# A change to a kernel

A Trainium2 kernel in raw Bass. Each change is traced through the code before it is run; then its result is given, and at the end why.

## The inputs

From the reference program:

~~~python
D_MODEL = 1024
BATCH = 1
SEQ = 256
DEPTH = 2
N_EVEN = (DEPTH + 1) // 2
N_ODD = DEPTH // 2
DIFF_HEADS = 4
DIFF_QK_DIM = 64
DIFF_V_DIM = 2 * DIFF_QK_DIM
ATTN_Q_BLOCK = 128
MOBA_HEADS = 4
MOBA_HEAD_DIM = 128
MOBA_BLOCK = 256
MOBA_TOPK = 3
MOBA_Q_CHUNK = 64
DIFF_QK_W = DIFF_HEADS * 2 * DIFF_QK_DIM
DIFF_V_W = DIFF_HEADS * DIFF_V_DIM
MOBA_W = MOBA_HEADS * MOBA_HEAD_DIM
HY_IN_W = 2 * DIFF_QK_W + DIFF_V_W + 3 * MOBA_W
HY_MIX_W = DIFF_V_W + MOBA_W
GLA_HEADS = 4
GLA_K_W = D_MODEL // 2
GLA_V_W = D_MODEL
GLA_DK = GLA_K_W // GLA_HEADS
GLA_DV = GLA_V_W // GLA_HEADS
GLA_GATE_RANK = 16
GLA_GATE_NORM = 16.0
GLA_CHUNK = 64
GLA_IN_W = 2 * GLA_K_W + 2 * GLA_V_W + GLA_GATE_RANK
D_FF = 4 * D_MODEL
ROPE_THETA = 10000.0
LN_EPS = 1e-5
RMS_EPS = 1e-5
DEEPNORM_ALPHA = (2 * DEPTH) ** 0.25
DEEPNORM_BETA = (8 * DEPTH) ** -0.25
N_MIXERS = 2
N_ATTN_LAYERS = (DEPTH + 1) // 2
N_POOL_LAYERS = DEPTH // 2
GRID_W = 64
EPS = 1e-6
HEAD_DIM = 64
N_KV_HEADS = 4
def setup_inputs(seed=0):
    out = dict(first_inputs(seed))
    for name, value in second_inputs(seed + 1).items():
        if name != "x":
            out[name + "_2"] = value
    return out
def setup_inputs(seed=0):
    import zlib
    import numpy as np
    out = dict(_drawn_inputs(seed))
    spreads = {}
    factors = {'diff_subln': 8.0,
     'gla_b_gate': 8.0,
     'gla_norm': 8.0,
     'attn_norm_2': 3.687,
     'attn_q_gain_2': 8.0,
     'attn_k_gain_2': 7.687,
     'xattn_norm_2': 7.551,
     'mem_norm_2': 5.282,
     'ffn_conv_b_2': 2.941}
    for name, (base, spread) in spreads.items():
        noise = np.random.default_rng([zlib.crc32(name.encode()), seed]).standard_normal(out[name].shape)
        drawn = base * np.exp(spread * noise) if base else spread * noise
        out[name] = jnp.asarray(drawn.astype(out[name].dtype))
    for name, factor in factors.items():
        out[name] = (out[name] * factor).astype(out[name].dtype)
    return out
~~~

## The kernel

This version passes the check below. Parts that the changes do not touch are left out, as marked.

~~~python
from contextlib import ExitStack
import numpy as np
import concourse.bass as bass
from concourse import mybir
from concourse.alu_op_type import AluOpType as ALU
ACT = mybir.ActivationFunctionType
AX = mybir.AxisListType.X
F32 = mybir.dt.float32
F32R = mybir.dt.float32r
BF16 = mybir.dt.bfloat16
U8 = mybir.dt.uint8
P = 128
D = 1024
T = 256
TT = T // P
# ... lines 16 to 30 left out
CH = 512
# ... lines 32 to 38 left out
C_IDENT = 0
C_MASK = C_IDENT + P
C_TRI = C_MASK + P
C_ROPE_D = C_TRI + P
C_ROPE_M = C_ROPE_D + 4 * 64
C_ROPE_X = C_ROPE_M + 4 * 128
C_ALL = C_ROPE_X + 4 * 64
# ... lines 46 to 50 left out
QK_SQ, QK_TMP, QK_P, QK_PT = 3072, 4096, 3072, 4096
# ... lines 52 to 116 left out
def build(nc, d):
    st, S = plan()
    out = d["out"]
    with ExitStack() as ctx:
        def sb(name, shape, dt=F32):
            return ctx.enter_context(nc.sbuf_tensor(name, shape, dt))
        def sem(name):
            return ctx.enter_context(nc.semaphore(name))
# ... lines 125 to 129 left out
        X = sb("X", [P, TT, D])
        xn = sb("xn", [P, TT, D])
        arena = sb("arena", [P, A_ALL])
        hh, hl = [nc.alloc_sbuf_tensor_at(name, [P, 2, 2, T], F32R, offset=nc.sbuf_base - 4 * (A_ALL - col)) for name, col in (("hh", FF_HH), ("hl", FF_HL))]
        qk = sb("qk", [P, 16, T])
        gains = sb("gains", [P, 2, D])
        con = sb("con", [P, C_ALL])
# ... lines 137 to 153 left out
        mx = sb("mx", [P, TT, 24])
        nb = sb("nb", [P, TT, 24])
        rs = sb("rs", [P, TT, 24])
        rr = sb("rr", [P, TT, 24])
        qsc = sb("qsc", [P, TT, 2, 16])
        one_row = sb("one_row", [1, P])
        pall = ctx.enter_context(nc.psum_tensor("ps", [P, 8, CH], F32))
        ps = [pall[:, i, :] for i in range(8)]
        xh, xl = xhl[:, :, 0, :], xhl[:, :, 1, :]
        ident = con[:, C_IDENT:C_IDENT + P]
        cmask = con[:, C_MASK:C_MASK + P]
        tri = con[:, C_TRI:C_TRI + P]
        def table(col, w):
            return con[:, col:col + TT * w].rearrange("p (t w) -> p t w", t=TT)
        rope_d = table(C_ROPE_D, 64), table(C_ROPE_D + 128, 64)
        rope_m = table(C_ROPE_M, 128), table(C_ROPE_M + 256, 128)
        rope_x = table(C_ROPE_X, 64), table(C_ROPE_X + 128, 64)
        def ar(col, *dims):
            n = int(np.prod(dims))
            v = arena[:, col:col + n]
            if len(dims) == 2:
                v = v.rearrange("p (a b) -> p a b", b=dims[1])
            elif len(dims) == 3:
                v = v.rearrange("p (a b c) -> p a b c", b=dims[1], c=dims[2])
            return v
        xflat = xn[:, :, :].rearrange("p t d -> p (t d)")
        mem = [qk[:, 8:16, :].rearrange("p a b -> p (a b)").rearrange("p (t d) -> p t d", t=TT), ar(XA_K, TT, D)]
        kv_out = ar(KV_OUT, 2, T)
        at_gain = ar(AT_G, 1, D)[:, 0, :]
        qk_hi = qk[:, 8:16, :].rearrange("p a b -> p (a b)")
# ... lines 184 to 186 left out
        kd = xn[:, 0, :].rearrange("p (t n) -> p t n", t=TT)
# ... lines 188 to 190 left out
        mix = qk[:, 0:8, :]
        cw_rows = qk[0:2 * FT2, 0:4, :].rearrange("p a b -> p (a b)").rearrange("p (l a f) -> p l a f", l=2, f=P)
        gE = xflat.rearrange("p (e h t) -> p e h t", e=2, t=T)
        gTmp = xflat[:, 1024:2048].rearrange("p (t n) -> p t n", t=TT)
        def bank2(b):
            return ps[b].rearrange("p (a t) -> p a t", t=T)
        def bank4(b):
            return ps[b].rearrange("p (a t) -> p a t", t=P)
        def halves(b):
            return [pall[:, b:b + 2, k * T:(k + 1) * T] for k in range(2)]
# ... lines 201 to 223 left out
        dve_order = sem("dve_order")
# ... lines 225 to 229 left out
        xn_ready = sem("xn_ready")
# ... lines 231 to 236 left out
        kz_ready = sem("kz_ready")
        maskbf_ready = sem("maskbf_ready")
        scores_ready = sem("scores_ready")
        nb_ready = sem("nb_ready")
        exp_done = sem("exp_done")
        moba_free = sem("moba_free")
        diff_w = sem("diff_w")
        pT_ready = sem("pT_ready")
# ... lines 245 to 250 stand in the diff
        hid_hi = sem("hid_hi")
        hid_lo = sem("hid_lo")
        conv_mid = sem("conv_mid")
        conv_tap = sem("conv_tap")
        gate_act = sem("gate_act")
# ... lines 256 to 281 left out
        pmix_done = sem("pmix_done")
        py_ready = sem("py_ready")
        out_done = sem("out_done")
        kv = nc.dram_tensor("kv", (4, P, CH), F32, kind="Internal").ap()
        block = ctx.enter_context(nc.Block())
# ... lines 287 to 316 stand in the diff
        def pbuf(kind):
            return {"diff": (HY_P, HY_PT), "moba": (HY_P, HY_PT), "gqa": (QK_P, QK_PT), "x": (XA_P, XA_PT)}[kind]
        GAINS = ["mem_norm0", "ln_mix_g0", "ln_mix_b0", "ln_ffn_g0", "ln_ffn_b0", "ln_mix_g1", "ln_mix_b1", "ln_ffn_g1", "ln_ffn_b1",
                 "mem_norm1", "xattn_norm0", "ffn_norm0", "pool_norm", "pool_scale", "xattn_norm1", "ffn_norm1", "final_norm"]
        GK = {g: k for k, g in enumerate(GAINS)}
        @block.sync
        def _(sp):
# ... lines 324 to 330 left out
            for t in range(TT):
                sp.wait_ge(xn_ready, xn_count("final", t))
                sp.dma_start(out[0, t * P:(t + 1) * P, :], xn[:, t, :]).then_inc(out_done, 16)
            sp.wait_ge(out_done, 16 * TT)
        @block.gpsimd
        def _(pool):
# ... lines 337 to 343 left out
            def step(ins):
                order[0] += 1
                ins.then_inc(pool_order, 1)
                pool.wait_ge(pool_order, order[0])
            def norm(name, nh, scale, eps, ln=False, col=0):
                for t in range(TT):
# ... lines 350 to 352 left out
                    step(nc.gpsimd.tensor_scalar(dst, src, scale, eps, ALU.mult, ALU.add))
# ... lines 354 to 364 left out
            def key_zeros(kind, js):
                for j in js:
                    ins = nc.gpsimd.memset(key_pairs(kind, j), 0.0)
                ins.then_inc(kz_ready, 1)
            key_zeros("diff", range(4))
# ... lines 370 to 384 left out
            norm("mem", 1, 1.0 / D, EPS_RMS2)
# ... lines 386 to 394 left out
            norm("ln_ffn0", 1, 1.0 / D, EPS_LN)
# ... lines 396 to 399 left out
            for lv in range(1, len(LEVELS) + 2):
# ... lines 401 to 403 left out
                if lv >= 3:
                    pool.wait_ge(zlev_ready, lv - 2)
                ins = nc.gpsimd.tensor_tensor(e2[:, :, 0, :], mid, b2[:, :, 0, :], ALU.subtract)
                if s < P:
                    ins = nc.gpsimd.tensor_tensor(e2[:, :, 1, :], b2[:, :, 1, :], mid, ALU.subtract)
# ... lines 409 to 415 stand in the diff
            nc.gpsimd.dma_start(at_gain, d["attn_norm"].partition_broadcast(P)).then_inc(at_gain_loaded, 16)
            norm("ln_ffn1", 1, 1.0 / D, EPS_LN)
            pool.wait_ge(x_ready, x_count("ffn1"))
            gain("mem_norm1", "xattn_norm0")
            load_mem(1)
            norm("attn", 1, 1.0 / D, EPS_RMS2)
# ... lines 422 to 430 left out
            norm("xattn0", 1, 1.0 / D, EPS_RMS2)
            pool.wait_ge(xn_ready, xn_count("xattn0"))
            gain("pool_norm")
            norm("ffn0", 1, 1.0 / D, EPS_RMS2)
            pool.wait_ge(xn_ready, xn_count("ffn0"))
# ... lines 436 to 439 left out
            norm("pool", 1, 1.0 / D, EPS_RMS2)
            pool.wait_ge(xn_ready, xn_count("pool"))
# ... lines 442 to 444 left out
            norm("xattn1", 1, 1.0 / D, EPS_RMS2)
            pool.wait_ge(xn_ready, xn_count("xattn1"))
            gain("final_norm")
            for name in ("ffn1", "final"):
                norm(name, 1, 1.0 / D, EPS_RMS2)
        @block.scalar
        def _(act):
            order = [0]
            def step(ins):
                order[0] += 1
                ins.then_inc(act_order, 1)
                act.wait_ge(act_order, order[0])
# ... lines 457 to 469 left out
            def copy_a(stage, k, dst, base=0):
                s = stage.s0 + k[1]
                act.wait_ge(bank_ready, stage.r0 + k[0] + 1)
                nc.scalar.activation(dst(0), ps[base + 2 * (k[0] % 2)][:, :], ACT.Copy).then_inc(bank_free, 1)
                act.wait_ge(slab_used, s + 2)
                nc.scalar.activation(dst(1), ps[base + 2 * (k[0] % 2) + 1][:, :], ACT.Copy).then_inc(bank_free, 1)
            def copy_b(stage, j, dst, scale=1.0, base=0):
                act.wait_ge(slab_used, stage.s0 + j + 1)
                nc.scalar.activation(dst, bank2(base + j % 4), ACT.Copy, scale=scale).then_inc(bank_free, 1)
# ... lines 479 to 481 left out
            def rms_stats(src, w, v, ts=range(TT), junk=xn):
# ... lines 483 to 490 left out
            def fill_out(gap, k=0):
# ... lines 492 to 496 left out
                dst = ar(XA_V, TT, D)[:, :, j * T:(j + 1) * T] if kind == "v" else xk[:, 2:4, :] if (l, j) == (1, 1) else kv_out
                nc.scalar.activation(dst, bank2(FILL_BANK[i]), ACT.Copy).then_inc(fill_done, 1)
# ... lines 499 to 501 left out
            def ln_squares(l):
                for t in range(TT):
                    act.wait_ge(mean_ready, TT * l + t + 1)
                    nc.scalar.activation(ar(SQ_JUNK, TT, D)[:, t, :], X[:, t, :], ACT.Square, bias=nmean[:, t:t + 1], accum_out=var[:, t, 0:1])\
                        .then_inc(var_ready, 1)
            def x_at(name):
                return lambda t: x_count(name, t)
            def blocks(base, fills, bank=4, fs=None):
                for f in fs or range(0, len(fills), 2):
                    kind, n = fills[f]
# ... lines 512 to 518 stand in the diff
                    else:
                        ins = nc.scalar.activation(qk[:, n:n + 2, :], bank2(bank + f % 4), ACT.Copy)
                    ins.then_inc(blk_act, 1)
            def softmax(pairs, q0, beside=None, before=None):
                def copy_pT(q):
                    kind, t, j = pairs[q - q0]
                    if kind != "diff":
                        return
                    w = width(kind, t)
                    act.wait_ge(pT_ready, q + 1)
                    if q >= 2:
                        act.wait_ge(pv_done, q - 1)
                    nc.scalar.activation(ar(HY_PT, 2, CH)[:, q % 2, 0:w], ps[ring(kind) + q % 2][:, 0:w], ACT.Copy).then_inc(wT_copied, 1)
                for q, (kind, t, j) in enumerate(pairs, q0):
                    w = width(kind, t)
                    pa, pt = pbuf(kind)
                    c = cols(kind, j)
# ... lines 536 to 543 stand in the diff
                    ins.then_inc(exp_done, 1)
                    if before:
                        before(q - q0)
                    if q > q0:
                        copy_pT(q - 1)
                    if beside:
                        beside(q - q0)
# ... lines 551 to 615 left out
            nc.scalar.dma_start(con[:, 0:C_ROPE_D], d["c_table"][:, 0:C_ROPE_D]).then_inc(con_loaded, 16)
# ... lines 617 to 619 left out
            nc.scalar.dma_start(con[:, C_ROPE_D:C_ALL], d["c_table"][:, C_ROPE_D:C_ALL]).then_inc(rope_loaded, 16)
# ... lines 621 to 624 left out
            for c in range(5):
                splits(g, 2 * c, 2 * c + 2)
                copy_nat(c)
                if c == 2:
                    rms_stats(mem[0], mem_loaded, lambda t: 16, junk=pall[:, 4:8, :].rearrange("p (t a) n -> p t (a n)", a=2))
            mem_prep(0)
            act.wait_ge(cw_T, 1)
            nc.scalar.activation(cw[:, :, :, :].rearrange("p l a j -> p (l a j)"), ps[7][:, 0:16 * FT2], ACT.Copy).then_inc(cw_done, 1)
            act.wait_ge(lam_sum, 1)
            nc.scalar.activation(lam[:, 0:2], lam[:, 2:4], ACT.Exp).then_inc(lam_exp, 1)
# ... lines 635 to 637 left out
            def diff_squares(t):
                act.wait_ge(pv_done, Q_HY + 6 * t + 4)
                nc.scalar.activation(ar(HY_SQ, TT, CH)[:, t, :], ps[out_bank("diff", t, 0)][:, :], ACT.Square).then_inc(sq_done, 1)
# ... lines 641 to 658 left out
            nc.scalar.activation(hlow, bank2(2)[:, 1, :], ACT.Copy).then_inc(bank_free, 1)
# ... lines 660 to 677 left out
            def exps(lv):
                act.wait_ge(d_ready, lv)
                E = gE[:, lv % 2]
                if lv <= len(LEVELS):
                    nc.scalar.activation(E, E, ACT.Exp).then_inc(e_ready, 1)
                else:
                    nc.scalar.activation(E[:, :, 0:P], E[:, :, 0:P], ACT.Exp)
                    nc.scalar.activation(E[:, :, P:T], ar(GL_B, 4, T)[:, :, P:T], ACT.Exp).then_inc(e_ready, 1)
# ... lines 686 to 756 left out
            for l in range(2):
# ... lines 758 to 776 left out
                if l == 0:
# ... lines 778 to 782 left out
                    for b in range(4):
                        act.wait_ge(pmix_ready, b + 1)
                        nc.scalar.activation(mix[:, 2 * b:2 * b + 2, :], bank2(4 + b), ACT.Copy).then_inc(pmix_done, 1)
# ... lines 786 to 793 left out
        def _(dve):
            order = [0]
            def step(ins):
                order[0] += 1
                ins.then_inc(dve_order, 1)
# ... lines 799 to 823 left out
            def mem_apply(l):
                gg = gain(f"mem_norm{l}")
                dve.wait_ge(mem_loaded, 16 * (l + 1))
                for t in range(TT):
                    if l == 0:
                        dve.wait_ge(rstd_ready, norm_count("mem", t))
                    nc.vector.scalar_tensor_tensor(mem[l][:, t, :], mem[l][:, t, :], rmem[:, t:t + 1], gg, ALU.mult, ALU.mult).then_inc(mem_normed, 1)
            def mem_prep(l):
                for t in range(TT):
                    for half in range(2):
                        dve.wait_ge(mem_hi, 4 * l + 2 * t + half + 1)
                        part = slice(4 * half, 4 * half + 4), slice(t * P, (t + 1) * P)
                        nc.vector.tensor_tensor(mT[:, part[0], 1, part[1]], bank4(4 + t + 2 * half), mT[:, part[0], 0, part[1]].bitcast(F32),
                                                ALU.subtract).then_inc(mem_lo, 1)
            def ln_part(c, t, wait_ct, base=0):
                cs = slice(c * CH, (c + 1) * CH)
                wait_ct(c, t)
                step(nc.vector.scalar_tensor_tensor(X[:, t, cs], X[:, t, cs], ALPHA, ps[base + 2 * c + t][:, :], ALU.mult, ALU.add))
# ... lines 842 to 846 left out
            def ln_center(kind, l, t):
                gg = gain(f"ln_{kind}_g{l}")
                dve.wait_ge(var_ready, norm_count(f"ln_{kind}{l}", t))
                step(nc.vector.scalar_tensor_tensor(X[:, t, :], X[:, t, :], mv[:, t, 0:1], gg, ALU.subtract, ALU.mult))
            def ln_scale(kind, l, t):
# ... lines 852 to 854 left out
                nc.vector.scalar_tensor_tensor(X[:, t, :], X[:, t, :], rstd[:, t, 0:1], bb, ALU.mult, ALU.add).then_inc(x_ready, 1)
# ... lines 856 to 864 left out
            def ln_ffn(l, f):
                w = wait_ffn(st[f"ffn{l}"].s0 + 2 * SQ_GROUPS, f)
                gg, bb = gain(f"ln_ffn_g{l}"), gain(f"ln_ffn_b{l}")
                for t in range(TT):
                    for c in range(2):
                        cs = slice(c * CH, (c + 1) * CH)
                        w(c, t)
                        step(nc.vector.scalar_tensor_tensor(X[:, t, cs], X[:, t, cs], ALPHA, ps[4 + 2 * c + t][:, :], ALU.mult, ALU.add,
                                                            accum_out=lnsum[:, t, c:c + 1]))
                    sync()
                    nc.vector.tensor_scalar(nmean[:, t:t + 1], lnsum[:, t, 0:1], lnsum[:, t, 1:2], -1.0 / D, ALU.add, ALU.mult)\
                        .then_inc(mean_ready, 1)
                    dve.wait_ge(mean_ready, TT * l + t + 1)
                    step(nc.vector.scalar_tensor_tensor(xn[:, t, :], X[:, t, :], nmean[:, t:t + 1], gg, ALU.add, ALU.mult))
                    sync()
                    dve.wait_ge(rstd_ready, norm_count(f"ln_ffn{l}", t))
                    nc.vector.scalar_tensor_tensor(X[:, t, :], xn[:, t, :], rstd[:, t, 0:1], bb, ALU.mult, ALU.add).then_inc(x_ready, 1)
# ... lines 882 to 895 left out
            def residual(c, t, wait_ct, base=0):
                cs = slice(c * CH, (c + 1) * CH)
                wait_ct(c, t)
                ins = nc.vector.tensor_tensor(X[:, t, cs], ps[base + 2 * c + t][:, :], X[:, t, cs], ALU.add)
# ... lines 900 to 910 left out
            def rms_apply(name, gain_name, src=X, dst=xn, done=xn_ready, ts=range(TT)):
                gg = gain(gain_name)
                for t in ts:
                    dve.wait_ge(rstd_ready, norm_count(name, t))
                    nc.vector.scalar_tensor_tensor(dst[:, t, :], src[:, t, :], rstd[:, t, 0:1], gg, ALU.mult, ALU.mult).then_inc(done, 1)
            def blocks(base, fills, bank=4, fs=None):
                for f in fs or range(1, len(fills), 2):
                    kind, n = fills[f]
# ... lines 919 to 925 stand in the diff
                    else:
                        ins = nc.vector.tensor_copy(qk[:, n:n + 2, :], bank2(bank + f % 4))
                    ins.then_inc(blk_dve, 1)
            def softmax(pairs, q0, after, first=None):
                def post(q):
                    kind, t, j = pairs[q - q0]
                    w = width(kind, t)
                    if kind == "diff":
                        c = cols(kind, j)
                        p = ar(pbuf(kind)[0], 2, 2, T)[:, q % 2]
                        dve.wait_ge(exp_done, q + 1)
                        step(nc.vector.reciprocal(rr[:, t, c:c + 2], rs[:, t, c:c + 2]))
                        sync()
                        step(nc.vector.tensor_scalar(p[:, 1, 0:w], p[:, 1, 0:w], rr[:, t, c + 1:c + 2], lam[:, 2:3], ALU.mult, ALU.mult))
                        sync()
                        nc.vector.scalar_tensor_tensor(p[:, 0, 0:w], p[:, 0, 0:w], rr[:, t, c:c + 1], p[:, 1, 0:w],
                                                       ALU.mult, ALU.subtract).then_inc(diff_w, 1)
                    else:
# ... lines 944 to 958 stand in the diff
                    if first and q == q0:
                        first()
                    if q > q0:
                        post(q - 1)
                    if q >= q0 + 3:
                        after(q - q0 - 3)
                post(q0 + len(pairs) - 1)
                for k in range(len(pairs) - 3, len(pairs)):
                    after(k)
            def heads_out(dst, src, col, n, w, t):
                return nc.vector.tensor_tensor(dst.rearrange("p (h w) -> p h w", w=w), src.rearrange("p (h w) -> p h w", w=w),
                                               rr[:, t, col:col + n].unsqueeze(2).to_broadcast([P, n, w]), ALU.mult)
            def rope(x, tmp, g, half, cos, sin):
                xg = x.rearrange("p (g a h) -> p g a h", a=2, h=half)
                tg = tmp.rearrange("p (g a h) -> p g a h", a=2, h=half)
                for a in range(2):
                    tab = sin[:, a * half:(a + 1) * half].unsqueeze(1).to_broadcast([P, g, half])
                    step(nc.vector.tensor_tensor(tg[:, :, a, :], xg[:, :, 1 - a, :], tab, ALU.mult))
                sync()
                xw = x.rearrange("p (g w) -> p g w", w=2 * half)
                step(nc.vector.tensor_tensor(xw, xw, cos.unsqueeze(1).to_broadcast([P, g, 2 * half]), ALU.mult))
                sync()
                return nc.vector.tensor_tensor(x, x, tmp, ALU.add)
            def ffn(name, base, lbase):
# ... lines 983 to 985 left out
                def group(g, i=None):
# ... lines 987 to 990 left out
                    nc.vector.scalar_tensor_tensor(h[:, g % 2, :], r[:, g % 2, :], 0.0, r[:, g % 2, :], ALU.max, ALU.mult).then_inc(hid_sq, 1)
# ... lines 992 to 1009 left out
            def conv(name, l, base, cbase, lbase):
# ... lines 1011 to 1017 left out
                def taps(part, dst, ft, e, i):
                    dve.wait_ge(conv_mid, at(i, 8, cbase + e + 1))
                    for a in range(2):
                        ins = nc.vector.scalar_tensor_tensor(dst[:, a, 1:T], u[:, part, a, 0:T - 1], cw[:, l, 0, bass.ds(at(i, 8, ft + a), 1)],
                                                             dst[:, a, 1:T], ALU.mult, ALU.add)
                    ins.then_inc(conv_tap, 1)
                    dve.wait_ge(conv_tap, at(i, 16, 2 * (cbase + e) + 1))
                    for a in range(2):
                        ins = nc.vector.scalar_tensor_tensor(dst[:, a, 0:T - 1], u[:, part, a, 1:T], cw[:, l, 2, bass.ds(at(i, 8, ft + a), 1)],
                                                             dst[:, a, 0:T - 1], ALU.mult, ALU.add)
                    ins.then_inc(conv_tap, 1)
                def group(g, i=None):
# ... lines 1030 to 1037 left out
                    nc.vector.tensor_tensor(h[:, g % 2, :], sg[:, g % 2, :], cv[:, g % 2].rearrange("p a t -> p (a t)"), ALU.mult).then_inc(hid_sq, 1)
# ... lines 1039 to 1063 left out
            nc.vector.tensor_reduce(lam[:, 2:4], pairs4[:, :, 0, :], AX, ALU.add).then_inc(lam_sum, 1)
            dve.wait_ge(con_loaded, 16)
            nc.vector.tensor_copy(maskbf, cmask).then_inc(maskbf_ready, 1)
            nc.vector.tensor_copy(identbf, ident).then_inc(maskbf_ready, 1)
# ... lines 1068 to 1082 left out
            for t in range(TT):
                rope(nat[:, t, 0:1024], xn[:, 0, :], 16, 32, rope_d[0][:, t, :], rope_d[1][:, t, :]).then_inc(rope_done, 1)
# ... lines 1085 to 1088 left out
            for t in range(TT):
                rope(nat[:, t, 1024:2048], xn[:, 0, :], 8, 64, rope_m[0][:, t, :], rope_m[1][:, t, :]).then_inc(rope_done, 1)
# ... lines 1091 to 1100 left out
            def moba_out(t):
                dve.wait_ge(pv_done, Q_HY + 6 * t + 6)
# ... lines 1103 to 1109 left out
            def diff_out(t):
                dve.wait_ge(rstd_ready, norm_count("hy_heads", t))
                dst = xn[:, t, 0:CH].rearrange("p (h w) -> p h w", w=P)
                step(nc.vector.tensor_tensor(dst, bank4(out_bank("diff", t, 0)), rstd[:, t, 0:4].unsqueeze(2).to_broadcast([P, 4, P]), ALU.mult))
                sync()
                nc.vector.tensor_tensor(dst, dst, subln[:, :].unsqueeze(1).to_broadcast([P, 4, P]), ALU.mult).then_inc(xn_ready, 1)
# ... lines 1116 to 1141 left out
            for t in range(TT):
                dve.wait_ge(ln_done, t + 1)
                nc.vector.scalar_tensor_tensor(gg[:, t, :], ps[4 + t][:, :], 0.0, gTmp[:, t, :], ALU.min, ALU.subtract).then_inc(g_ready, 1)
# ... lines 1145 to 1147 left out
            def decayed(lv):
# ... lines 1149 to 1155 left out
                nc.vector.tensor_tensor(z2[:, :, 1, :], q2[:, :, 1, :], e2[:, :, 1, :], ALU.mult).then_inc(zlev_ready, 1)
# ... lines 1157 to 1169 left out
            for t in range(TT):
                rv = ar(A_NAT, TT, 2048)[:, t, D:2 * D].rearrange("p (h w) -> p h w", w=T)
                dve.wait_ge(r_act, t + 1)
                nc.vector.tensor_tensor(rv, rv, glag[:, :].unsqueeze(1).to_broadcast([P, 4, T]), ALU.mult).then_inc(sr_done, 1)
            def gla_sums(t):
                dve.wait_ge(sq_done, TT + t + 1)
                nc.vector.tensor_reduce(var[:, t, 0:4], xn[:, t, :].rearrange("p (h w) -> p h w", w=T), AX, ALU.add).then_inc(var_ready, 1)
            gla_sums(0)
            splits(st["fillC"], 0, 1)
            for t in range(TT):
                dve.wait_ge(rstd_ready, norm_count("gla_heads", t))
                for hp in range(2):
                    step(nc.vector.tensor_tensor(xn[:, t, hp * CH:(hp + 1) * CH].rearrange("p (h w) -> p h w", w=T), bank2(t + 2 * hp),
                                                 rstd[:, t, 2 * hp:2 * hp + 2].unsqueeze(2).to_broadcast([P, 2, T]), ALU.mult))
                sync()
                dve.wait_ge(sr_done, t + 1)
                nc.vector.tensor_tensor(xn[:, t, :], xn[:, t, :], ar(A_NAT, TT, 2048)[:, t, D:2 * D], ALU.mult).then_inc(xn_ready, 1)
# ... lines 1187 to 1204 left out
            def head_sums(c, t):
                h0, nh = QK_HEADS[c]
                dve.wait_ge(sq_done, 2 * TT + 2 * c + t + 1)
                nc.vector.tensor_reduce(var[:, t, h0:h0 + nh], ar(QK_SQ, 2, CH)[:, t, 0:64 * nh].rearrange("p (h w) -> p h w", w=64),
                                        AX, ALU.add).then_inc(var_ready, 1)
            def axial(c, t):
# ... lines 1211 to 1217 left out
                for b in range(2):
                    step(nc.vector.tensor_tensor(t5[:, :, :, b, :], x5[:, :, :, 1 - b, :],
                                                 s5[:, :, b, :].unsqueeze(1).to_broadcast([P, nh, 2, 16]), ALU.mult))
# ... lines 1221 to 1223 left out
                step(nc.vector.tensor_tensor(x3, x3, ropeg[:, k, t, :].unsqueeze(1).to_broadcast([P, nh, 64]), ALU.mult))
# ... lines 1225 to 1229 left out
            for t in range(TT):
                x3 = nat[:, t, D:D + 256].rearrange("p (h w) -> p h w", w=64)
                dve.wait_ge(rstd_ready, norm_count("qk_k", t))
                step(nc.vector.tensor_tensor(x3, x3, rstd[:, t, 16:20].unsqueeze(2).to_broadcast([P, 4, 64]), ALU.mult))
# ... lines 1234 to 1240 left out
            for c in (1, 2):
# ... lines 1242 to 1250 left out
                if c == 1:
                    blocks(8, QK_FILLS, 0, (1,))
                for t in range(TT):
                    head_sums(c, t)
            blocks(8, QK_FILLS, 0, (3, 5))
            for t in range(TT):
                dve.wait_ge(rstd_ready, norm_count("qk_q1", t))
# ... lines 1258 to 1274 stand in the diff
            residual_rms(st["wo"], "xattn0", "xattn_norm0")
            for l in range(2):
                prep(f"xq{l}")
                if l == 0:
                    splits(st["wo"], 3, 4)
                    splits(st["fillG"], 0, 1)
                splits(st[f"xq{l}"], 0, 4)
                def xa_after(k):
                    t, j = k // 2, k % 2
                    dve.wait_ge(pv_done, Q_XA[l] + k + 1)
                    step(nc.vector.reciprocal(rr[:, t, 2 * j:2 * j + 2], rs[:, t, 2 * j:2 * j + 2]))
                    sync()
                    ins = heads_out(xn[:, t, j * CH:(j + 1) * CH], ps[4 + 2 * t + j][:, :], 2 * j, 2, T, t)
                    if j == 1:
                        ins.then_inc(xn_ready, 1)
                softmax(XA_PAIRS, Q_XA[l], lambda k: None)
# ... lines 1291 to 1307 left out
                if l == 0:
# ... lines 1309 to 1312 left out
                    for t in range(TT):
                        for c in range(2):
                            cs = slice(c * CH, (c + 1) * CH)
                            dve.wait_ge(py_ready, 2 * t + c + 1)
                            step(nc.vector.tensor_tensor(xn[:, t, cs], ps[2 * t + c][:, :], gs[:, cs], ALU.mult))
                            sync()
                            ins = nc.vector.tensor_tensor(X[:, t, cs], X[:, t, cs], xn[:, t, cs], ALU.add)
# ... lines 1320 to 1325 left out
        def _(pe):
            def slab(s, i=None, step=0):
                pe.wait_ge(wl_ready, at(i, step, s + 1))
            def prep(src, w, v, base=0, warm=0, ts=range(TT)):
                for t in ts:
# ... lines 1331 to 1333 left out
                    for half in range(2):
                        for k in range(4):
                            c = (4 * half + k) * P
                            ins = nc.tensor.transpose(ps[base + t + 2 * half][:, k * P:(k + 1) * P], src[:, t, c:c + P], ident)
                        ins.then_inc(tr_done, 1)
            def stay_warm(n, bank):
                for _ in range(n):
                    nc.tensor.matmul(ps[bank][:, :], zero_bf[:, 0:P], zero_bf[:, :], start=True, stop=True)
            def chunk_a(stage, c, j, free=None, base=0, between=None, x=(xh, xl)):
                for half in range(2):
# ... lines 1344 to 1346 left out
                    for t in range(TT):
# ... lines 1348 to 1351 left out
                        o = ps[base + 2 * (c % 2) + t][:, :]
                        ts = slice(t * P, (t + 1) * P)
# ... lines 1354 to 1464 left out
            def down_part(s, par, t, c, last=False):
                wa, wb = pair(s, D)
                o = ps[4 + 2 * c + t][:, :]
                ts, cs = slice(t * P, (t + 1) * P), slice(c * CH, (c + 1) * CH)
# ... lines 1469 to 1541 left out
            def blocks(base, fills, src, w, v, warm=0, warm_at=0, bank=4, fs=None):
                ea = (base + 1) // 2
                fs = fs or range(len(fills))
                for f in fs:
                    if f == warm_at:
                        stay_warm(warm, 0 if bank else 7)
# ... lines 1548 to 1552 left out
                    for a in range(2):
                        for t in range(TT):
                            ins = nc.tensor.transpose(bank2(bank + f % 4)[:, a, t * P:(t + 1) * P], src(2 * f + a, t), ident)
                    ins.then_inc(blk_T, 1)
            def scores(q, bank, kind, t, j):
                w = width(kind, t)
# ... lines 1559 to 1571 stand in the diff
                        if kind == "moba":
                            ins = nc.tensor.matmul(o, qk[:, 8 + 2 * j + u, ts], qk[:, 12 + 2 * j + u, 0:w], start=False, stop=True, skip_group_check=True)
                        else:
                            for k in range(2):
                                b = 2 * (2 * j + u) + k
                                kb = kv_out[:, b, :] if q >= Q_XA[1] and b < 2 else xk[:, b, :]
                                ins = nc.tensor.matmul(o, qk[:, b, ts], kb, start=(k == 0), stop=(k == 1))
                ins.then_inc(scores_ready, 1)
            ndiff = [0]
            copied = [0, 0]
            def probs_T(q, kind, t, j):
                w = width(kind, t)
                p = ar(pbuf(kind)[0], 2, 2, T)[:, q % 2]
                if kind == "diff":
                    ndiff[0] += 1
# ... lines 1587 to 1610 stand in the diff
                        o, vc, vw = bank[:, h * P:(h + 1) * P], 2560 + h * P, P
                    elif kind == "gqa":
                        o, vc, vw = bank[:, (h % 8) * 64:(h % 8 + 1) * 64], 1280 + (h // 4) * 64, 64
                    else:
                        o, vc, vw = bank[:, u * T:(u + 1) * T], h * T, T
                    for k in range(n):
                        c = u * w + k * P
                        ins = nc.tensor.matmul(o, pT[:, c:c + P], v[:, k, vc:vc + vw], start=(k == 0), stop=(k == n - 1))
                ins.then_inc(pv_done, 1)
            def attention(pairs, q0, v, started=0):
                n = ring(pairs[0][0])
                for k in range(started, n - 1):
                    scores(q0 + k, k, *pairs[k])
                for k, pair in enumerate(pairs):
                    a = k + n - 1
                    if a < len(pairs):
                        scores(q0 + a, a % n, *pairs[a])
                    probs_T(q0 + k, *pair)
                    if k:
                        values(q0 + k - 1, *pairs[k - 1], v)
                values(q0 + len(pairs) - 1, *pairs[-1], v)
# ... lines 1632 to 1646 left out
            for l in range(2):
                for a in range(4):
                    c = (4 * l + a) * 2 * FT2
                    ins = nc.tensor.transpose(ps[7][:, c:c + 2 * FT2], cw_rows[:, l, a, :], con[0:2 * FT2, C_IDENT:C_IDENT + 2 * FT2])
            ins.then_inc(cw_T, 1)
            nat = ar(A_NAT, TT, 3072)
            pe.wait_ge(kz_ready, 1)
# ... lines 1654 to 1667 left out
            project_out(st["hy_out"], xn, xn_ready, xn_at("hy_heads"))
# ... lines 1669 to 1682 left out
            for t in range(TT):
                nc.tensor.matmul(ps[4 + t][:, :], one_row[:, :], bgate, start=True, stop=False)
                nc.tensor.matmul(ps[4 + t][:, :], hlow[:, t * P:(t + 1) * P], wup, start=False, stop=True).then_inc(z_ready, 1)
# ... lines 1686 to 1693 left out
            def level(lv):
# ... lines 1695 to 1702 left out
                for t in range(1 if lv == 8 else TT):
                    ts = slice(t * P, (t + 1) * P)
                    if lv >= 2:
                        pe.wait_ge(lv_done, 2 * (lv - 2) + t + 1)
                    for h in range(4):
                        o = bank4(4 + 2 * (lv % 2) + t)[:, h, :]
                        if lv == 0:
                            ins = nc.tensor.matmul(o, qk[:, 4 + h, ts], qk[:, h, ts], start=True, stop=True)
# ... lines 1711 to 1723 left out
            for t in range(TT):
                if t == 1:
                    pe.wait_ge(a01_done, 1)
                for h in range(4):
                    o = bank2(t + 2 * (h // 2))[:, h % 2, :]
# ... lines 1729 to 1733 left out
            project_out(st["gla_out"], xn, xn_ready, xn_at("gla_heads"))
            fill("D")
# ... lines 1736 to 1740 left out
            prep(xn, xn_ready, xn_at("attn"))
            pe.wait_ge(fill_done, 6)
            nat = ar(A_NAT, TT, 1536)
            def qk_blocks(fs, warm=0):
                blocks(8, QK_FILLS, lambda b, t: kd[:, t, b * P:(b + 1) * P] if b < 4 else nat[:, t, (b - 4) * P:(b - 3) * P],
                       rope_done, lambda f: 4 + 2 * (f // 2 + 1), warm=warm, warm_at=None, bank=0, fs=fs)
            for c in range(3):
# ... lines 1748 to 1754 stand in the diff
            fill("F", 1)
            qk_blocks(range(4, 6))
            blocks_done(8, QK_FILLS)
            pe.wait_ge(fill_done, 8)
            attention(QK_PAIRS, Q_QK, nat)
            project_out(st["wo"], xn, xn_ready, xn_at("qk_heads"), lambda: mem_prep(1))
            fill("G")
            for l in range(2):
                g = st[f"xq{l}"]
                prep(xn, xn_ready, xn_at(f"xattn{l}"))
# ... lines 1765 to 1769 left out
                attention(XA_PAIRS, Q_XA[l], ar(XA_V, TT, D))
                project_out(st[f"xo{l}"], xn, xn_ready, xn_at(f"x_heads{l}"))
                if l == 0:
                    fill("H")
                prep(xn, xn_ready, xn_at(f"ffn{l}"), warm=14 * l)
                pe.wait_ge(fill_done, 10)
                conv(f"conv{l}", 2 * SQ_GROUPS + CV_GROUPS * l)
                if l == 0:
# ... lines 1778 to 1781 left out
                    for t in range(TT):
                        pe.wait_ge(xn_ready, xn_count("pool", t))
                    for ct in range(KT):
                        for t in range(TT):
                            lo, hi = (0, P + POOL_REACH) if t == 0 else (P - POOL_REACH, T)
                            ins = nc.tensor.matmul(bank2(4 + ct // 2)[:, ct % 2, lo:hi], xn[:, t, ct * P:(ct + 1) * P],
# ... lines 1788 to 1793 left out
                    for t in range(TT):
                        for gr in range(4):
                            o = ps[2 * t + gr // 2][:, (gr % 2) * T:(gr % 2 + 1) * T]
# ... lines 1797 to 1837 left out
def slabs(a):
# ... lines 1839 to 1842 left out
    def rows(w, g):
        return [w[g * T:(g + 1) * T].reshape(2, P, D)]
# ... lines 1845 to 1914 left out
        for kind in ("mix", "ffn"):
# ... lines 1916 to 1931 left out
~~~

## The check

Each version is built for the chip and then run in the instruction-level simulator with its race detector on. The run must end, and the outputs must be finite and agree with the reference within bounds. A version can fail by a data race, a semaphore race, a deadlock, NaN or inf, wrong values, a read of memory that it has not written, or a refusal by the build. The simulator fills memory that was never written with NaN and refuses most reads of bytes that still belong to an earlier tile.

## Change 1, to the kernel above

~~~diff
--- before.py
+++ after.py
@@ -245,6 +245,7 @@
         pT_copied = sem("pT_copied")
         wT_copied = sem("wT_copied")
         pv_done = sem("pv_done")
+        half_out = sem("half_out")
         sq_done = sem("sq_done")
         up_low = sem("up_low")
         hid_sq = sem("hid_sq")
@@ -287,30 +288,36 @@
         HY_PAIRS = []
         for t in range(TT):
             HY_PAIRS += [("diff", t, h) for h in range(4)] + [("moba", t, j) for j in range(2)]
-        QK_PAIRS = [("gqa", t, j) for t in range(TT) for j in range(8)]
+        QK_PAIRS = [("gqa", t, j) for t in range(TT) for j in range(4)]
         XA_PAIRS = [("x", t, j) for t in range(TT) for j in range(2)]
         Q_HY, Q_QK = 0, len(HY_PAIRS)
         Q_XA = [Q_QK + len(QK_PAIRS), Q_QK + len(QK_PAIRS) + len(XA_PAIRS)]
         SCALE = {"diff": 64 ** -0.5, "moba": 128 ** -0.5, "gqa": 64 ** -0.5, "x": 256 ** -0.5}
         HY_FILLS = [(None, 0), (None, 2), ("diff", 0), ("diff", 2)] + [(None, b) for b in (8, 10, 12, 14)]
-        QK_FILLS = [("gqa", 0), ("gqa", 4)] + [(None, b) for b in (0, 2, 4, 6)]
+        QK_FILLS = [(None, b) for b in (8, 10, 0, 2, 4, 6)]
         def cols(kind, j):
-            return {"diff": 2 * j, "moba": 8 + 2 * j, "gqa": 2 * j, "x": 2 * j}[kind]
+            return {"diff": 2 * j, "moba": 8 + 2 * j, "gqa": 4 * j, "x": 2 * j}[kind]
         def key_pairs(kind, j):
-            if kind == "gqa":
-                return qk[:, 8 + 2 * (j // 2):10 + 2 * (j // 2), :]
             if j < 2:
                 return qk[:, 4 + 2 * j:6 + 2 * j, :]
             return xn[:, 1, :].rearrange("p (b t) -> p b t", t=T)[:, 2 * (j - 2):2 * (j - 2) + 2, :]
         def ring(kind):
-            return 2 if kind == "x" else 3
+            return 2 if kind in ("x", "gqa") else 3
+        def heads(kind):
+            return 4 if kind == "gqa" else 2
+        def score_bank(kind, slot, w):
+            if kind == "gqa":
+                return pall[:, 2 * slot:2 * slot + 2, :].rearrange("p u (j s) -> p j u s", s=T)
+            return bank2(slot)[:, :, 0:w]
+        def gqa_pT(q):
+            return qk[:, 12:16, :].rearrange("p a b -> p (a b)") if q % 2 else con[:, C_ROPE_D:C_ALL]
         def out_bank(kind, t, j):
             if kind == "diff":
                 return 5 if t == 0 else 7
             if kind == "moba":
                 return 6
             if kind == "gqa":
-                return (5, 6, 7, 5)[2 * t + j // 4]
+                return 6 + j // 2
             return 4 + 2 * t + j
         def width(kind, t):
             return P * (t + 1) if kind in ("diff", "moba") else T
@@ -409,7 +416,6 @@
                 ins.then_inc(d_ready, 1)
             norm("gla_heads", 4, 1.0 / 256, EPS_RMS1)
             pool.wait_ge(xn_ready, xn_count("gla_heads"))
-            key_zeros("gqa", range(0, 8, 2))
             norm("ln_mix1", 1, 1.0, EPS_LN, ln=True)
             pool.wait_ge(x_ready, x_count("mix1"))
             gain("ln_ffn_g1", "ln_ffn_b1")
@@ -512,7 +518,7 @@
                     act.wait_ge(blk_T, base + f + 1)
                     if kind:
                         for a in range(2):
-                            kp = key_pairs(kind, n + a * (2 if kind == "gqa" else 1))
+                            kp = key_pairs(kind, n + a)
                             for u in range(2):
                                 hs = slice(64 * u, 64 * u + 64)
                                 ins = nc.scalar.activation(kp[hs, u, :], bank2(bank + f % 4)[hs, a, :], ACT.Copy)
@@ -536,8 +542,9 @@
                     act.wait_ge(nb_ready, q + 1)
                     if q >= 2:
                         act.wait_ge(pT_ready, q - 1)
-                    for u in range(2):
-                        ins = nc.scalar.activation(ar(pa, 2, 2, T)[:, q % 2, u, 0:w], bank2((q - q0) % ring(kind))[:, u, 0:w], ACT.Exp,
+                    for u in range(heads(kind)):
+                        sc = score_bank(kind, (q - q0) % ring(kind), w)
+                        ins = nc.scalar.activation(ar(pa, 2, heads(kind), T)[:, q % 2, u, 0:w], sc[:, u // 2, u % 2, :] if kind == "gqa" else sc[:, u, :], ACT.Exp,
                                                    bias=nb[:, t, c + u:c + u + 1],
                                                    scale=qsc[:, t, 0, c + u:c + u + 1] if kind == "gqa" else SCALE[kind],
                                                    accum_out=rs[:, t, c + u:c + u + 1])
@@ -919,7 +926,7 @@
                     dve.wait_ge(blk_T, base + f + 1)
                     if kind:
                         for a in range(2):
-                            kp = key_pairs(kind, n + a * (2 if kind == "gqa" else 1))
+                            kp = key_pairs(kind, n + a)
                             for u in range(2):
                                 hs = slice(64 * u, 64 * u + 64)
                                 ins = nc.vector.tensor_copy(kp[hs, u, :], bank2(bank + f % 4)[hs, a, :])
@@ -944,15 +951,21 @@
                         dve.wait_ge(pT_ready, q + 1)
                         if q >= 2:
                             dve.wait_ge(pv_done, q - 1)
-                        nc.vector.tensor_copy(ar(pbuf(kind)[1], 2, CH)[:, q % 2, 0:2 * w], ps[ring(kind) + q % 2][:, 0:2 * w]).then_inc(pT_copied, 1)
+                        if kind == "gqa":
+                            ins = nc.vector.tensor_copy(gqa_pT(q), pall[:, 4:6, :].rearrange("p b s -> p (b s)"))
+                        else:
+                            ins = nc.vector.tensor_copy(ar(pbuf(kind)[1], 2, CH)[:, q % 2, 0:2 * w], ps[ring(kind) + q % 2][:, 0:2 * w])
+                        ins.then_inc(pT_copied, 1)
                 for q, (kind, t, j) in enumerate(pairs, q0):
                     w = width(kind, t)
                     c = cols(kind, j)
                     dve.wait_ge(scores_ready, q + 1)
-                    step(nc.vector.tensor_reduce(mx[:, t, c:c + 2], bank2((q - q0) % ring(kind))[:, :, 0:w], AX, ALU.max))
+                    most = mx[:, t, c:c + heads(kind)]
+                    step(nc.vector.tensor_reduce(most.rearrange("p (j u) -> p j u", u=2) if kind == "gqa" else most,
+                                                 score_bank(kind, (q - q0) % ring(kind), w), AX, ALU.max))
                     sync()
                     if kind == "gqa":
-                        ins = nc.vector.tensor_tensor(nb[:, t, c:c + 2], mx[:, t, c:c + 2], qsc[:, t, 1, c:c + 2], ALU.mult)
+                        ins = nc.vector.tensor_tensor(nb[:, t, c:c + 4], most, qsc[:, t, 1, c:c + 4], ALU.mult)
                     else:
                         ins = nc.vector.tensor_scalar(nb[:, t, c:c + 2], mx[:, t, c:c + 2], -SCALE[kind], None, ALU.mult)
                     ins.then_inc(nb_ready, 1)
@@ -1258,17 +1271,16 @@
                 step(nc.vector.tensor_scalar(qsc[:, t, 0, :], rstd[:, t, 0:16], SCALE["gqa"], None, ALU.mult))
                 step(nc.vector.tensor_scalar(qsc[:, t, 1, :], rstd[:, t, 0:16], -SCALE["gqa"], None, ALU.mult))
             sync()
-            def qk_heads(t):
-                dve.wait_ge(pv_done, Q_QK + 8 * t + 8)
-                step(nc.vector.reciprocal(rr[:, t, 0:16], rs[:, t, 0:16]))
+            def qk_heads(t, c):
+                dve.wait_ge(pv_done, Q_QK + 4 * t + 2 * c + 2)
+                step(nc.vector.reciprocal(rr[:, t, 8 * c:8 * c + 8], rs[:, t, 8 * c:8 * c + 8]))
                 sync()
-                heads_out(xn[:, t, 0:CH], ps[out_bank("gqa", t, 0)][:, :], 0, 8, 64, t)
-                heads_out(xn[:, t, CH:D], ps[out_bank("gqa", t, 4)][:, :], 8, 8, 64, t).then_inc(xn_ready, 1)
-            softmax(QK_PAIRS, Q_QK, lambda k: qk_heads(0) if k == 7 else None)
+                heads_out(xn[:, t, c * CH:(c + 1) * CH], ps[out_bank("gqa", t, 2 * c)][:, :], 8 * c, 8, 64, t).then_inc(xn_ready if c else half_out, 1)
+            softmax(QK_PAIRS, Q_QK, lambda k: qk_heads(k // 4, k % 4 // 2) if k in (1, 3, 5) else None)
             prep("wo", ts=(0,))
             dve.wait_ge(wl_ready, st["wo"].s0 + LOOKAHEAD)
             splits(st["wo"], 0, 1)
-            qk_heads(1)
+            qk_heads(1, 1)
             prep("wo", ts=(1,))
             mem_apply(1)
             mem_prep(1)
@@ -1559,13 +1571,16 @@
                 if kind == "x" and t == 0:
                     pe.wait_ge(bank_free, st[f"xq{Q_XA.index(q - j)}"].f0 + 4 + 2 * (j + 1))
                 ts = slice(t * P, (t + 1) * P)
-                both = bank2(bank)[:, :, 0:w]
+                both = score_bank(kind, bank, w)
                 if kind in ("diff", "moba"):
                     nc.tensor.matmul(bank2(bank)[:, :, ts], identbf, maskbf.unsqueeze(1).to_broadcast([P, 2, P]), start=True, stop=False, skip_group_check=True)
                 if kind == "diff":
                     ins = nc.tensor.matmul(both, qk[:, j, ts], key_pairs(kind, j)[:, :, 0:w], start=False, stop=True, skip_group_check=True)
                 elif kind == "gqa":
-                    ins = nc.tensor.matmul(both, qk[:, j, ts], key_pairs(kind, j), start=True, stop=True)
+                    for a in range(2):
+                        for u in range(2):
+                            hs = slice(64 * u, 64 * u + 64)
+                            ins = nc.tensor.matmul(both[:, a, u, :], qk[hs, 2 * j + a, ts], qk[hs, 8 + j, :], start=True, stop=True)
                 else:
                     for u in range(2):
                         o = bank2(bank)[:, u, 0:w]
@@ -1587,24 +1602,31 @@
                     pe.wait_ge(diff_w, ndiff[0])
                 else:
                     pe.wait_ge(exp_done, q + 1)
-                for u in range(1 if kind == "diff" else 2):
+                if kind == "gqa":
+                    p = ar(QK_P, 2, 4, T)[:, q % 2]
+                    if q > Q_QK:
+                        pe.wait_ge(pT_copied, copied[0] + 1)
+                for u in range(1 if kind == "diff" else heads(kind)):
                     for k in range(w // P):
                         c = u * w + k * P
-                        ins = nc.tensor.transpose(ps[ring(kind) + q % 2][:, c:c + P], p[:, u, k * P:(k + 1) * P], ident)
+                        o = ps[4 + c // CH][:, c % CH:c % CH + P] if kind == "gqa" else ps[ring(kind) + q % 2][:, c:c + P]
+                        ins = nc.tensor.transpose(o, p[:, u, k * P:(k + 1) * P], ident)
                 ins.then_inc(pT_ready, 1)
             def values(q, kind, t, j, v):
                 w = width(kind, t)
-                pT = ar(pbuf(kind)[1], 2, CH)[:, q % 2]
+                pT = gqa_pT(q) if kind == "gqa" else ar(pbuf(kind)[1], 2, CH)[:, q % 2]
                 copied[kind == "diff"] += 1
                 pe.wait_ge(wT_copied if kind == "diff" else pT_copied, copied[kind == "diff"])
                 n = w // P
                 if kind == "moba" and t:
                     pe.wait_ge(moba_free, 1)
-                if kind == "gqa" and t and j >= 4:
+                if kind == "gqa" and t and j == 0:
+                    pe.wait_ge(half_out, 1)
+                if kind == "gqa" and t and j == 2:
                     pe.wait_ge(xn_ready, xn_count("qk_heads", 0))
                 bank = ps[out_bank(kind, t, j)]
-                for u in range(1 if kind == "diff" else 2):
-                    h = j if kind == "diff" else 2 * j + u
+                for u in range(1 if kind == "diff" else heads(kind)):
+                    h = j if kind == "diff" else heads(kind) * j + u
                     if kind == "diff":
                         o, vc, vw = bank[:, j * P:(j + 1) * P], 2048 + j * P, P
                     elif kind == "moba":
@@ -1748,7 +1770,6 @@
                 if c == 2:
                     qk_blocks(range(2))
                 chunk_a(st["qkv"], c, 2 * c, base=4)
-            pe.wait_ge(kz_ready, 2)
             pe.wait_ge(bank_free, st["qkv"].f0 + 4 + 4)
             fill("F")
             qk_blocks(range(2, 4))
~~~

### Trace

1. The hunks, in order.
   - New semaphore `half_out`.
   - `QK_PAIRS` goes from 16 to 8 entries. `QK_FILLS` becomes six plain copies to qk blocks 8, 10, 0, 2, 4, 6. `cols("gqa")` is 4j, `ring("gqa")` is 2 and `heads` is 4. `score_bank` gives two PSUM banks per slot. `gqa_pT` uses `qk[:, 12:16]` or `con[:, C_ROPE_D:C_ALL]`. `out_bank` is 6 + j//2.
   - `key_zeros("gqa", ...)` is removed on Pool.
   - Block copies on ScalarE and VectorE lose the gqa stride.
   - Exp covers four heads, with P at `ar(QK_P, 2, 4, T)`.
   - VectorE copies 1024 pT columns, and max and `nb` are four wide.
   - `qk_heads(t, c)` is split by half.
   - Scores become four K=64 matmuls. `probs_T` goes to banks 4 and 5 with a new `pT_copied` wait. `values` waits on `half_out`.
   - PE drops `kz_ready >= 2`.

2. Key layout. Fill f transposes `src(2f+a, t)`, and blocks 0 to 3 come from `kd`. Fills 0 and 1 now land as qk 8, 9 and 10, 11. The old code copied both partition halves of one block into a pair: `kp[hs, u, :]` from `bank2(...)[hs, a, :]`, pair n+2a. Block b was therefore used for key head b on rows 0:64 for u=0 and on rows 64:128 for u=1. New `qk[hs, 8 + j, :]` reads the same data without padding. Old query block i used pair i//2; new blocks 2j+a use head j. For j=3 these are blocks 6, 7 and key block 11. The zero half is no longer read, so the memset is not needed.

3. Does dropping `kz_ready` lose an order? The removed wait ordered Pool's memset of qk 8:16 against PE and the fills. Pool no longer touches those blocks there, and the printed `blocks` bodies wait on `blk_T`, not `kz_ready`. The remaining printed wait, `kz_ready >= 1`, is still met by the "diff" call. Every `QK_FILLS` entry now has kind None, so each block is written whole before `scores` reads it, with `blocks_done` in between.

4. Scores hardware legality. `score_bank` maps [a, u] to bank 2·slot+u, columns 256a. The matmuls start at partition 0 (u=0) or 64 (u=1), on both operands alike. The Trainium skill's PSUM page warns that different row tiles must not write one bank at once. Here u=0 writes only bank 2·slot and u=1 only bank 2·slot+1, so the row tiles never share a bank. Within a bank, the second `start=True` clears bits of a finished one-matmul group, which loses nothing. Output is 256 fp32 columns inside one bank.

5. Pair counts. `Q_QK` = 12, so gqa has q = 12..19 and `Q_XA` = [20, 24]. Score slots: 12 uses banks 0, 1; 13 uses 2, 3; 14 uses 0, 1. PE issues scores(14) at k=1, after probs_T(12) waited `exp_done >= 13`. That exp followed `nb_ready`, which followed the max. Both readers of the slot are finished. The same holds for scores(19), after probs_T(17).

6. Is single-buffered pT in banks 4, 5 overwritten early? `copied[0]` is 4 after the four moba pairs. At q=13 no gqa `values` has run, so PE waits `pT_copied >= 5`, the copy of q=12. At q=16, values 12, 13, 14 have run: the wait is 8, the copy of q=15. At q=19 the wait is 11, the copy of q=18. Each is exactly the preceding copy.

7. Does that wait close a cycle? At PE k=1, scores(14) has been issued. VectorE does nb(13), then post(12), which needs `pT_ready >= 13` (issued at k=0) and `pv_done >= 11` (already met). At k=7, post(18) needs scores(19), issued at k=6, pT_ready 19 from k=6 and pv_done 17, i.e. values(16), issued at k=5. No cycle.

8. SBUF pT slots: q=12 writes the rope columns of `con`, 4·64+4·128+4·64 = 1024 wide; q=13 writes qk 12:16, also 4·256 = 1024. Reuse at q waits `pv_done >= q-1`, so values(q-2) is complete. The identity lies at column 0, outside the range. `axial` and both `rope` loops precede this on VectorE. `ropeg` setup is left out, as are any later uses of rope tables.

9. Other users of qk 12:16. Old key pairs held 8:16 throughout this attention, so tenants had to be away then too. New is that the last reader is values(19), not a scores matmul. A load into this area gated by `scores_ready` would become unsafe, but the definition of `xk` and its loading lines are left out. No printed line shows such a gate.

10. Probability buffer: 2·4·256 = 2048 columns from 3072 ends at 5120, where the old `QK_PT` (4096 + 1024) ended. Nothing printed uses `QK_PT` now for gqa. `QK_SQ` and `QK_TMP` share it, but VectorE's users precede `nb_ready`, which exp awaits. Exp at q waits `pT_ready >= q-1`, so the transpose of q-2 has read its slot.

11. Indices. Exp u=3 reads `sc[:, 1, 1, :]`, bank 2·slot+1, columns 256:512, the result for a=1, u=1. Max writes (j u) order, the same 4j+2a+u as `qsc`. The transposes put head u at columns 256u of the joined 1024, and `values` reads `u * w + k * P`. For j=2, h = 8..11 fill bank 7 columns 0:256; v column 1280 + 64·(h//4). These agree. Each head's two value matmuls run back to back, so a later start clears only finished bits.

12. Output banks. q=12, 13 write bank 6 and 14, 15 bank 7; t=1 repeats. `after(1)` runs `qk_heads(0,0)` with `pv_done >= 14` and increments `half_out`. values(16) waits `half_out >= 1` before writing bank 6. `after(3)` runs (0,1) at 16, raising `xn_ready`; values(18) waits for it. While bank 6 is read, PE writes only bank 7, and conversely. (1,0) at 18 comes through `after(5)`; (1,1) at 20. `half_out` gets 2 in order from one engine, and its only wait is for 1.

13. Do these waits hang? VectorE reaches `after(1)` in iteration 4, needing scores(16), issued at k=3, and values(13), issued at k=2. PE waits for it at k=5. `after(3)` in iteration 6 needs scores(18) from k=5, post(17) from transposes at k=5, and values(15) from k=4; PE waits at k=7. Both are met. `xn_ready` still gains one per t, so `xn_count` keeps its meaning.

14. Bank hand-over into attention: fills use banks 0 to 3, and `blocks_done` precedes `attention`. The last fills need `rope_done` of the final qkv chunk, hence its copies out of PSUM. `fill_done >= 8` covers fill F. Afterwards `prep("wo")` writes banks 0 to 3, last read by exp(19), which PE awaited; `mem_prep(1)` uses 4 to 7, behind `mem_apply(1)`, which follows `qk_heads(1,1)` on VectorE.

15. Weighing. No printed line breaks an order, count or index. The riskiest new access is the pT write into qk 12:16 and `con`; reuse within attention is closed by `dve.wait_ge(pv_done, q - 1)`. The tenant arriving after attention stays unseen, a residual chance of a race; an omitted wait on an old pair count would be another. The forecast is that the version passes.

Verdict before the run: it passes the check (chance of passing: 82 in 100).

### Result

The version passed the check. It also gave the right result on a Trainium2 chip.

## Why change 1 passed

A near version failed with a data race:

~~~text
PsumBankConflict: PSUM bank conflict (core 0): DVE READ(ps) and the earlier PE WRITE(ps) both use PSUM bank 0, partitions 0-31, and nothing orders them: the earlier instruction is PE instruction #3607 and engine DVE is only synchronized with PE instructions through #3606.
Prior Instruction I-8438 :  PE Matmult out=[dt.float32@ps_set+256:[[4096, 128], [1, 256]]] in=[dt.float32@qk_set+2048:[[4096, 64], [1, 256]], dt.float32@qk_set+256:[[4096, 64], [1, 128]]] start_tensor_calc=True stop_tensor_calc=True tile_size=(64, 128) tile_position=(0, 0) 
[cut]
~~~

From that version to this one (the hunks that bear on the fault; 7 others are left out):

~~~diff
--- before.py
+++ after.py
@@ -303,9 +303,13 @@
             return xn[:, 1, :].rearrange("p (b t) -> p b t", t=T)[:, 2 * (j - 2):2 * (j - 2) + 2, :]
         def ring(kind):
-            return {"x": 2, "gqa": 4}.get(kind, 3)
-        def score_bank(kind, slot):
+            return 2 if kind in ("x", "gqa") else 3
+        def heads(kind):
+            return 4 if kind == "gqa" else 2
+        def score_bank(kind, slot, w):
             if kind == "gqa":
-                return pall[:, 2 * (slot // 2):2 * (slot // 2) + 2, (slot % 2) * T:(slot % 2 + 1) * T]
-            return bank2(slot)
+                return pall[:, 2 * slot:2 * slot + 2, :].rearrange("p u (j s) -> p j u s", s=T)
+            return bank2(slot)[:, :, 0:w]
+        def gqa_pT(q):
+            return qk[:, 12:16, :].rearrange("p a b -> p (a b)") if q % 2 else con[:, C_ROPE_D:C_ALL]
         def out_bank(kind, t, j):
             if kind == "diff":
@@ -947,13 +952,19 @@
                         if q >= 2:
                             dve.wait_ge(pv_done, q - 1)
-                        nc.vector.tensor_copy(ar(pbuf(kind)[1], 2, CH)[:, q % 2, 0:2 * w], ps[ring(kind) + q % 2][:, 0:2 * w]).then_inc(pT_copied, 1)
+                        if kind == "gqa":
+                            ins = nc.vector.tensor_copy(gqa_pT(q), pall[:, 4:6, :].rearrange("p b s -> p (b s)"))
+                        else:
+                            ins = nc.vector.tensor_copy(ar(pbuf(kind)[1], 2, CH)[:, q % 2, 0:2 * w], ps[ring(kind) + q % 2][:, 0:2 * w])
+                        ins.then_inc(pT_copied, 1)
                 for q, (kind, t, j) in enumerate(pairs, q0):
                     w = width(kind, t)
                     c = cols(kind, j)
                     dve.wait_ge(scores_ready, q + 1)
-                    step(nc.vector.tensor_reduce(mx[:, t, c:c + 2], score_bank(kind, (q - q0) % ring(kind))[:, :, 0:w], AX, ALU.max))
+                    most = mx[:, t, c:c + heads(kind)]
+                    step(nc.vector.tensor_reduce(most.rearrange("p (j u) -> p j u", u=2) if kind == "gqa" else most,
+                                                 score_bank(kind, (q - q0) % ring(kind), w), AX, ALU.max))
                     sync()
                     if kind == "gqa":
-                        ins = nc.vector.tensor_tensor(nb[:, t, c:c + 2], mx[:, t, c:c + 2], qsc[:, t, 1, c:c + 2], ALU.mult)
+                        ins = nc.vector.tensor_tensor(nb[:, t, c:c + 4], most, qsc[:, t, 1, c:c + 4], ALU.mult)
                     else:
                         ins = nc.vector.tensor_scalar(nb[:, t, c:c + 2], mx[:, t, c:c + 2], -SCALE[kind], None, ALU.mult)
@@ -1561,5 +1572,5 @@
                     pe.wait_ge(bank_free, st[f"xq{Q_XA.index(q - j)}"].f0 + 4 + 2 * (j + 1))
                 ts = slice(t * P, (t + 1) * P)
-                both = bank2(bank)[:, :, 0:w]
+                both = score_bank(kind, bank, w)
                 if kind in ("diff", "moba"):
                     nc.tensor.matmul(bank2(bank)[:, :, ts], identbf, maskbf.unsqueeze(1).to_broadcast([P, 2, P]), start=True, stop=False, skip_group_check=True)
@@ -1567,7 +1578,8 @@
                     ins = nc.tensor.matmul(both, qk[:, j, ts], key_pairs(kind, j)[:, :, 0:w], start=False, stop=True, skip_group_check=True)
                 elif kind == "gqa":
-                    for u in range(2):
-                        hs = slice(64 * u, 64 * u + 64)
-                        ins = nc.tensor.matmul(score_bank(kind, bank)[:, u, :], qk[hs, j, ts], qk[hs, 8 + j // 2, :], start=True, stop=True)
+                    for a in range(2):
+                        for u in range(2):
+                            hs = slice(64 * u, 64 * u + 64)
+                            ins = nc.tensor.matmul(both[:, a, u, :], qk[hs, 2 * j + a, ts], qk[hs, 8 + j, :], start=True, stop=True)
                 else:
                     for u in range(2):
~~~

The fragile place is a PSUM score bank that one engine still reads while PE writes the next pair.

In the near version `ring` was 4, and `score_bank` put slots 0 and 1 in the two halves of banks 0 and 1. PE issued the next scores ahead, and `dve.wait_ge(scores_ready, q + 1)` covers only the scores of q. The printed matmul writes `ps_set+256` from `qk_set+256` (query block 1) and `qk_set+2048` (key block 8). That is pair 13, u=0, upper half of bank 0. VectorE was synchronized only through #3606, likely the last matmul of pair 12. The DVE read is not named; likely it is the `tensor_reduce` of pair 12 on bank 0. Disjoint columns do not help: the Trainium skill's PSUM page says guard by bank and quadrant.

Now `pall[:, 2 * slot:2 * slot + 2, :]` gives each slot two whole banks, holding all four heads of one pair. Pair 12 has banks 0 and 1, pair 13 banks 2 and 3. Pair 14 reuses 0 and 1 only after `pe.wait_ge(exp_done, q + 1)` in `probs_T(12)`. That exp follows `nb_ready`, hence the max, so both readers are done. The single pT pair, banks 4 and 5, is held by `pe.wait_ge(pT_copied, copied[0] + 1)`.

The trace in hindsight. The forecast was right. Step 5 decided it: it assigned whole bank pairs to slots and tied reuse to `exp_done >= 13`; the near version's message shows what that separation prevents. Step 6, with waits of 5, 8 and 11, closed the pT banks. One clause is false: step 3 says that the removed `kz_ready` wait ordered the memset against the fills, but that wait stood after `qk_blocks(range(2))`, the only two fills that wrote qk 8:16, so it could order the memset only against later PE work; the conclusion of step 3 stands, since Pool no longer writes there. Step 9, on later tenants of qk 12:16, and step 14, on fill F and the bank hand-over, rested partly on left-out lines, as did step 2 on the contents of `kd`. The pass settles those doubts for the simulator, and the stated correct result supports the values on the chip.

To carry over. When score slots in PSUM are re-laid out for run-ahead writes, check that no two slots in flight share a bank and quadrant, even at disjoint columns, and that slot reuse waits for every reader.
